# A change to a kernel

A Trainium2 kernel in Tile. Each change is traced through the code before it is run; then its result is given, and at the end why.

## The inputs

From the reference program:

~~~python
D_MODEL = 1024
BATCH = 1
SEQ = 1024
DEPTH = 1
D_MIX = D_MODEL
ATT_HEADS = 8
HEAD_DIM = 64
D_ATT = ATT_HEADS * HEAD_DIM
D_CONV = D_MIX - D_ATT
DILATED_PATTERNS = ((128, 1), (512, 4), (2048, 16))
ROPE_THETA = 500000.0
ROT_DIM = HEAD_DIM // 4
CONV_WIDTH = 31
N_MEM = 256
XATT_HEADS = 4
XATT_HEAD_DIM = D_MODEL // XATT_HEADS
D_FF = 4 * D_MODEL
D_IN = 3 * D_ATT + 2 * D_CONV
EPS = 1e-6
NEG_INF = -1e30
GRID_W = 64
N_ATT_HEADS = 8
ATT_HEAD_DIM = 64
D_ATT_2 = N_ATT_HEADS * ATT_HEAD_DIM
WIN_H_MAX = 8
WIN_W = 16
Q_BLOCK_W = 16
KV_BLOCK_W = Q_BLOCK_W + WIN_W
N_COL_BLOCKS = GRID_W // Q_BLOCK_W
D_REC = D_MODEL
N_REC_BLOCKS = 16
REC_BLOCK = D_REC // N_REC_BLOCKS
CONV_W = 4
LRU_C = 8.0
N_DIR = 2
D_FF_2 = 4 * D_MODEL
D_IN_2 = 3 * D_ATT_2 + 2 * D_REC + 2 * D_MODEL
SPLITS = [int(v) for v in np.cumsum([D_ATT_2, D_ATT_2, D_ATT_2, D_REC, D_REC, D_MODEL])]
_drawn_inputs = setup_inputs
def setup_inputs(seed=0):
    out = dict(first_inputs(seed))
    for name, value in second_inputs(seed + 1).items():
        if name != "x":
            out[name + "_2"] = value
    return out
def setup_inputs(seed=0):
    import zlib
    import numpy as np
    out = dict(_drawn_inputs(seed))
    spreads = {}
    factors = {'norm_mix_g': 4.801,
     'conv_ln_g': 3.589,
     'conv_ln_b': 3.203,
     'norm_x_g': 8.0,
     'norm_mem_g': 8.0,
     'norm_mlp_g': 7.876,
     'rpb_2': 56.895,
     'b_rg_a_2': 28.092,
     'b_rg_i_2': 8.0}
    for name, (base, spread) in spreads.items():
        noise = np.random.default_rng([zlib.crc32(name.encode()), seed]).standard_normal(out[name].shape)
        drawn = base * np.exp(spread * noise) if base else spread * noise
        out[name] = __import__('jax').numpy.asarray(drawn.astype(out[name].dtype))
    for name, factor in factors.items():
        out[name] = (out[name] * factor).astype(out[name].dtype)
    return out
~~~

## The kernel

This version passes the check below. Parts that the changes do not touch are left out, as marked.

~~~python
import math
from collections import deque
from contextlib import ExitStack
import concourse.bass as bass
import concourse.tile as tile
from concourse import mybir
from concourse.masks import make_identity
F32 = mybir.dt.float32
F32R = mybir.dt.float32r
I32 = mybir.dt.int32
BF16 = mybir.dt.bfloat16
AF = mybir.ActivationFunctionType
ALU = mybir.AluOpType
AX = mybir.AxisListType.X
PSUM = bass.MemoryType.PSUM
DRAM = bass.MemoryType.DRAM
P = 128
S = 1024
# ... lines 19 to 26 left out
class Builder:
    def __init__(self, tc, ctx, ins, out):
        self.tc, self.nc, self.i, self.out = tc, tc.nc, ins, out
# ... lines 30 to 36 left out
        self.ps2 = pool("ps2", bufs=2, space=PSUM)
# ... lines 38 to 41 left out
        self.wlo = None
        self.banks = 2
        self.added = {}
        self.bg = deque()
    def nm(self, s="t"):
        self.n += 1
        return f"{s}{self.n}"
    def layout(self, ff):
        self.stage.close()
# ... lines 51 to 63 stand in the diff
            self.rpool = pool("ffr", 2)
            self.wpool2 = pool("ffw1", 4)
            self.prpool = pool("ffp", 3)
        else:
            self.wpool = pool("wsp", NW)
            self.rpool = pool("raw", 2)
            self.wk = pool("wk", 3)
    def pr(self, name="pr"):
        return (self.prpool if self.ff else self.wk).tile([P, 384], F32, tag="pr", name=self.nm(name), bufs=3)
    def slot(self, i, shape=(P, 1024), dt=F32, name="sl"):
        return self.slots.tile(list(shape), dt, tag=f"s{i}", name=self.nm(name))
    def mm(self):
        self.nmm += 1
        tag = ("mm", "pv", "sc")[self.nmm % self.banks] if self.wide else "mm"
        return self.ps2.tile([P, 512], F32, tag=tag, name=self.nm("mm"))
    def pv(self):
        return self.ps2.tile([P, 512], F32, tag="pv", name=self.nm("pv"))
    def sc(self):
        return self.ps2.tile([P, 512], F32, tag="sc", name=self.nm("sc"))
    def tp(self):
        return self.ps2.tile([P, 512], F32, tag="tp", name=self.nm("tp"))
    def t2k(self, shape=(P, 512), dt=F32):
        return self.wk.tile(list(shape), dt, tag="t2k", name=self.nm("t2k"), bufs=12 if self.ff else 4)
    def ev(self, shape=(P, 512), dt=F32):
        return self.wk.tile(list(shape), dt, tag="ev", name=self.nm("ev"), bufs=2)
    def small(self, n=1, tag="s1", bufs=None):
        return self.sm.tile([P, n], F32, tag=f"{tag}_{n}", name=self.nm("sm"), bufs=bufs or (4 if n < 8 else 2))
    def pump(self, us, after=None):
        with ExitStack() if after is None else self.tc.issue_after(after.ins):
            while self.bg and us > 0:
                cost, fn = self.bg.popleft()
# ... lines 95 to 98 left out
    def split(self, hi, lo, src, scale=None, eng=None):
        nc = self.nc
        if scale is None:
            nc.scalar.activation(hi, src, AF.Copy)
            (eng or nc.vector).tensor_tensor(out=lo, in0=src, in1=fp(hi), op=ALU.subtract)
        else:
            nc.scalar.activation(hi, src, AF.Copy, scale=scale)
            nc.vector.scalar_tensor_tensor(
                out=lo, in0=src, scalar=scale, in1=fp(hi), op0=ALU.mult, op1=ALU.subtract
            )
    def wtile(self, shape, dt=F32R, name="w"):
        return self.wpool.tile(list(shape), dt, tag="w", name=self.nm(name))
    def w_s(self, *parts):
        tiles = []
        for hf in range(2):
            raw = self.rpool.tile([P, 4, 256], F32, tag="raw", name=self.nm("raw"))
# ... lines 115 to 123 left out
            self.split(hi, lo, raw, eng=self.wlo)
            tiles.append((hi, lo))
        def get(k, c0, c1):
            hi, lo = tiles[k // 4]
            return hi[:, k % 4, c0:c1], lo[:, k % 4, c0:c1]
        return get
    def w_t(self, w):
        raw = self.rpool.tile([P, 1024], F32, tag="raw", name=self.nm("raw"))
        self.wq.dma_start(out=raw, in_=w)
        hi, lo = self.wtile([P, 1024]), self.wtile([P, 1024])
        self.split(hi, lo, raw)
        return hi, lo
    def mm3(self, ps, pairs):
        nc = self.nc
        n = len(pairs)
        for i, ((sh, sl), (mh, ml)) in enumerate(pairs):
            nc.tensor.matmul(ps, sh, mh, start=(i == 0), stop=False)
            nc.tensor.matmul(ps, sh, ml, start=False, stop=False)
            self.last = nc.tensor.matmul(ps, sl, mh, start=False, stop=(i == n - 1))
    def halves(self, *slots, nk=KT, name="x"):
        n = nk // 2
        res = []
        for s in slots:
            hi = [self.slot(s[q], (P, 2, 512), F32R, name + "h") for q in range(n)]
            lo = [self.slot(s[n + q], (P, 2, 512), F32R, name + "l") for q in range(n)]
            res.append([(hi[k // 2][:, k % 2, :], lo[k // 2][:, k % 2, :]) for k in range(nk)])
        return res
    def gemm_s(self, w, c0, xT, evac, js=(0, 1)):
        nc = self.nc
        if not self.wide and len(js) > 1:
            for j in js:
                self.gemm_s(w, c0, xT, evac, (j,))
            return
        pj = {j: self.mm() for j in js}
        nk = len(xT[0])
        for k in range(nk):
            wh, wl = w(k, c0, c0 + P)
            for q in range(3):
                for j in js:
                    xh, xl = xT[j][k]
                    a, b = ((wh, xh), (wh, xl), (wl, xh))[q]
                    self.last = nc.tensor.matmul(pj[j], a, b, start=(k == 0 and q == 0), stop=(k == nk - 1 and q == 2))
        with self.tc.high_priority(offset=400):
            for j in js:
                evac(j, pj[j])
    def tok(self, xT, t):
        o = (t % 4) * P
        return [tuple(a[:, o : o + P] for a in x) for x in xT[t // 4]]
    def down(self, h, ts, chunk, ws, tok0=0, scale=None):
        part = lambda c, t: c[:, t * P - tok0 : t * P - tok0 + P] if not isinstance(c, list) else c[t // 4][:, t % 4 * P : t % 4 * P + P]
        for t in ts:
            for n in range(2):
                ps = self.mm()
                self.mm3(
                    ps,
                    [
                        ((part(ch, t), part(cl, t)), (wh[:, n * 512 : n * 512 + 512], wl[:, n * 512 : n * 512 + 512]))
                        for (ch, cl), (wh, wl) in zip(chunk, ws)
# ... lines 182 to 184 left out
                if scale is None:
                    self.added[t] = self.nc.vector.tensor_tensor(out=hs, in0=hs, in1=ps, op=ALU.add)
                else:
                    self.added[t] = self.nc.vector.scalar_tensor_tensor(
                        out=hs, in0=ps, scalar=scale[:, t : t + 1], in1=hs, op0=ALU.mult, op1=ALU.add
                    )
    def transposes(self, dst, srcs):
        for i, s in enumerate(srcs):
            self.nc.tensor.transpose(dst[:, i * P : (i + 1) * P], s, self.ident)
    def rsqrt(self, v, n=1):
        nc = self.nc
        r, t, hv = (self.small(8, f"rs{i}", bufs=4)[:, :n] for i in range(3))
        ts = lambda o, a, s1, s2, p0, p1: nc.vector.tensor_scalar(out=o, in0=a, scalar1=s1, scalar2=s2, op0=p0, op1=p1)
        tt = lambda o, a, q: nc.vector.tensor_tensor(out=o, in0=a, in1=q, op=ALU.mult)
# ... lines 199 to 201 left out
        for _ in range(3):
# ... lines 203 to 209 left out
    def mean_sq(self, out, src, junks=None):
        nc = self.nc
        for t, x in enumerate(src):
            junk = junks[t] if junks else self.t2k((P, 1024), BF16)
            nc.scalar.activation(junk, x, AF.Square, accum_out=out[:, t : t + 1])
        nc.vector.tensor_scalar(out=out, in0=out, scalar1=1.0 / D, scalar2=EPS, op0=ALU.mult, op1=ALU.add)
    def rms(self, src, junks=None):
        ms = self.small(8, "ms", bufs=4)[:, : len(src)]
        self.mean_sq(ms, src, junks)
        return self.rsqrt(ms, len(src))
    def to_T(self, srcs, g0, g, xT, ahead=400):
        o = (g0 % 4) * P
        with self.tc.high_priority(offset=ahead):
            for k in range(KT):
                ps = self.sc() if k % 2 else self.tp()
                self.transposes(ps, [y[:, k * P : (k + 1) * P] for y in srcs])
                hi, lo = xT[g0 // 4][k]
                self.split(hi[:, o : o + 256], lo[:, o : o + 256], ps[:, :256], scale=g[:, k : k + 1])
# ... lines 228 to 254 left out
        ps = self.tp()
# ... lines 256 to 313 left out
def mix_part(b):
# ... lines 315 to 329 left out
    xT = b.halves(range(0, 8), range(8, 16))
# ... lines 331 to 387 left out
    for p in range(4):
        w = b.w_s(w_in[:, p * P : p * P + P], w_in[:, 512 + p * P : 512 + p * P + P])
        for half in range(2):
# ... lines 391 to 402 left out
            tt = lambda o, a, c, op: nc.vector.tensor_tensor(out=o, in0=a, in1=c, op=op)
# ... lines 404 to 454 left out
    last = []
# ... lines 456 to 493 left out
def dilated_pair(b, p, masks, result):
# ... lines 495 to 511 left out
    for c in range(4):
        o = vA[c // 2][(c % 2) * 64 : (c % 2) * 64 + 64]
        for t0, n, l0 in ((0, 1, 0), (1, 6, 16), (7, 1, 192)):
            src = bass.AP(vap.tensor, vap.offset + (c * 256 + l0) * 512 + p * P, [[512, 64], [32 * 512, n], [1, P]])
# ... lines 516 to 521 left out
    def unit(hh, kind, t):
# ... lines 523 to 550 left out
        def values(pt, kb):
            if kb == 0 and t % 4 == 0:
                pvs[0] = b.pv().rearrange("p (u n) -> p u n", u=4)
            pv = pvs[0]
            nc.tensor.matmul(pv[:, t % 4, 0:96], pt[:, kb, :], vs[kb][:, vo : vo + 96], start=(kb == 0), stop=(kb == 1))
            if kb == 1 and t % 4 == 3:
                nc.scalar.copy(out=O[kind][:, t - 3 : t + 1, hh, :], in_=pv[:, :, f0 - vo : f0 - vo + 64])
        return scores, values
    attend(b, [unit(hh, kind, t) for hh in range(2) for kind in (1, 0) for t in range(8)], 2, lambda: b.pump(1.2))
    tt = lambda o, a, c, op: nc.vector.tensor_tensor(out=o, in0=a, in1=c, op=op)
# ... lines 561 to 569 left out
    tt(eA, M, nA, ALU.subtract)
    tt(eB, M, nB, ALU.subtract)
# ... lines 572 to 583 left out
    for kind, o_ in enumerate(O):
        wb = wc[:, kind * 16 : kind * 16 + 16].rearrange("p (h t) -> p t h", h=2).unsqueeze(3).broadcast_to([P, 8, 2, 64])
        tt(o_, o_, wb, ALU.mult)
    for j in range(2):
        at = b.t2k()
        ps = b.tp()
# ... lines 590 to 593 left out
        ps = b.tp()
# ... lines 595 to 597 left out
        result(p, j, lambda hi, lo: b.split(v3(hi), v3(lo), at.rearrange("p (c l) -> p l c", c=4)))
def softmax_probs(b, sc, msk, nm, den, n):
    pr = b.pr("pr")[:, :n]
    b.nc.vector.tensor_tensor_reduce(
        out=sc, in0=sc, in1=msk, scale=-1.0, scalar=3e38, op0=ALU.add, op1=ALU.min, accum_out=nm
    )
    b.nc.scalar.activation(pr, sc, AF.Exp, scale=-1.0, bias=nm, accum_out=den)
    return pr
def transposed(b, pr, nb, on_act):
# ... lines 607 to 610 left out
    pt = b.wk.tile([P, 3, P], F32, tag="pt", name=b.nm("pt"), bufs=3)[:, :nb, :]
    src = tp[:, : nb * P].rearrange("p (q n) -> p q n", q=nb)
    if on_act:
        b.nc.scalar.copy(out=pt, in_=src)
    else:
        b.nc.vector.tensor_copy(out=pt, in_=src)
# ... lines 617 to 633 left out
def cross_part(b, h):
    nc, i = b.nc, b.i
    b.banks = 2
    xT = b.halves(range(0, 8), range(8, 16))
    rr = b.rsqrt(b.raw_T(h, b.g_x, xT), NT)
    lru_consts(b)
    pend = None
    for hd in range(4):
# ... lines 642 to 648 left out
        def proj(j):
            xq[j] = tuple(b.slot(24 + (j * 2 + s), (P, 2, 512), F32R, "xq") for s in range(2))
            for m in range(2):
                b.gemm_s(
                    w, m * P, xT, lambda j_, ps: b.split(xq[j_][0][:, m, :], xq[j_][1][:, m, :], ps, scale=0.0625), js=(j,)
                )
                b.drain()
        def soft(j):
            qh, ql = xq[j]
            pTs = [b.tp() for _ in range(2)]
            for t4 in range(4):
# ... lines 660 to 662 left out
                nm, den, rd = b.small(1, "nm"), b.small(1, "den"), b.small(1, "rd")
                r = rr[:, 4 * j + t4 : 4 * j + t4 + 1]
                nc.vector.tensor_reduce(out=nm, in_=sc[:, :256], axis=AX, op=ALU.max, negate=True)
                nc.vector.tensor_tensor(out=nm, in0=nm, in1=r, op=ALU.mult)
                pr = b.pr("pr")[:, :256]
                nc.scalar.activation(pr, sc[:, :256], AF.Exp, scale=r, bias=nm, accum_out=den)
# ... lines 669 to 673 left out
            for kb in range(2):
                hi, lo = b.t2k(dt=F32R), b.t2k(dt=F32R)
                b.split(hi, lo, pTs[kb])
                pT.append((hi, lo))
            return pT
        def values(pT):
            oh, ol = (b.slot(28 + s, (P, 2, 512), F32R, "xo") for s in range(2))
            for m in range(2):
                ps = b.mm()
                b.mm3(ps, [((xv[:, kb, 0, m * P : m * P + P], xv[:, kb, 1, m * P : m * P + P]), pT[kb]) for kb in range(2)])
                b.split(oh[:, m, :], ol[:, m, :], ps)
            return [(oh[:, m, :], ol[:, m, :]) for m in range(2)]
        proj(0)
        p0 = soft(0)
# ... lines 688 to 691 left out
        o0 = values(p0)
        p1 = soft(1)
        b.down(h, range(4), o0, wo, tok0=0)
        pend = (values(p1), wo)
    b.down(h, range(4, 8), *pend, tok0=512)
def ff_part(b, h, g, w_up, w_down, side=()):
    b.layout("up")
    hid = b.dram.tile([32, P, S], F32, name=b.nm("hid_d"))
    h_d = b.dram.tile([S, D], F32, name=b.nm("h_d"))
    ff_up(b, h, g, w_up, hid, h_d, side)
    b.layout("down")
    return ff_down(b, h_d, hid, w_down)
def ff_up(b, h, g, w_up, hid, h_d, side):
# ... lines 705 to 710 stand in the diff
            b.wq.dma_start(
                out=raw[k],
                in_=w_up[k * 512 : (k + 1) * 512, c * 256 : (c + 1) * 256].rearrange("(k p) n -> p k n", p=P),
# ... lines 714 to 724 stand in the diff
        part(5, s1)
        tt(blk(1, 0), blk(0, 0), blk(1, 0), ALU.subtract)
        tt(s1, s1, blk(0, 0), ALU.subtract)
        part(6, s1)
        tt(blk(0, 1), blk(0, 1), s1, ALU.subtract)
        part(3, blk(0, 1))
        part(7, blk(1, 0))
# ... lines 732 to 744 stand in the diff
            if t % 2 == 0:
                ys = [b.slot(12 + t + q, name="xn") for q in range(2)]
                r = b.rms(h[t : t + 2], ys)
            y = ys[t % 2]
            nc.vector.tensor_scalar(out=y, in0=h[t], scalar1=r[:, t % 2 : t % 2 + 1], scalar2=None, op0=ALU.mult)
            nc.gpsimd.dma_start(out=h_d[t * P : (t + 1) * P, :], in_=h[t])
            out.append(y)
        return out
    def turned(xn, k, at):
        r = b.slot(at, (P, 2, 512), name="r")
        for n in range(2):
# ... lines 756 to 758 left out
            nc.scalar.activation(r[:, n], ps, AF.Copy, scale=g[:, kk : kk + 1])
        return r[:, 0], r[:, 1]
    r1 = []
    with b.tc.high_priority(offset=400):
        xn = normed(0)
        for k in range(4):
            r1.append(turned(xn, k, 8 + k))
            xpart(1, k, r1[k][0])
            xpart(2, k, r1[k][1])
# ... lines 768 to 799 stand in the diff
        if opens:
            banks[c, bank] = b.ps2.tile([P, 512], F32, tag={"a": "mm", "b": "pv", "c": "sc"}[bank], name=b.nm("ff"))
        ps = banks[c, bank]
        wh, wl = W[c][i]
        for k in range(4):
            xh, xl = X[i][k]
            for q, (l, r) in enumerate(((wh, xh), (wh, xl), (wl, xh))):
                b.last = nc.tensor.matmul(
                    ps, l[:, k, :], r, start=(opens and k == 0 and q == 0), stop=(k == 3 and q == 2), skip_group_check=True
                )
        with b.tc.high_priority(offset=400):
            if i == 1:
                sums[c, 1] = b.t2k()
                nc.scalar.copy(out=sums[c, 1], in_=ps)
                return
            if i in (5, 6):
# ... lines 816 to 845 stand in the diff
def ff_down(b, h_d, hid, w_down):
    nc = b.nc
    C = 16
    tt = lambda o, x, y, op: nc.vector.tensor_tensor(out=o, in0=x, in1=y, op=op)
    lsrc = lambda i, k, c: hid[2 * c + k, :, i * 512 : (i + 1) * 512]
    rsrc = lambda k, n, c: w_down[(2 * c + k) * P : (2 * c + k + 1) * P, n * 512 : (n + 1) * 512]
    def kept(tile):
        ts = [tile(q) for q in range(C // 2)]
        return [ts[c // 2][:, c % 2, :] for c in range(C)]
    slot = lambda i: b.slot(i, (P, 2, 512), name="keep")
    A = kept(slot)
    B = kept(lambda q: slot(8 + q))
    Z = kept(lambda q: slot(24 + q) if q < 7 else b.keeps[8])
    Y = kept(lambda q: b.keeps[q])
# ... lines 860 to 862 left out
    def dma(dst, src):
        with ExitStack() if state["dma"] is None else b.tc.issue_after(state["dma"].ins):
            state["dma"] = nc.sync.dma_start(out=dst, in_=src)
    def stream(key, src):
        flow[key] = b.xpool.tile([P, 512], F32, tag="x", name=b.nm("x"))
        dma(flow[key], src)
# ... lines 869 to 872 left out
    sub, add = ALU.subtract, ALU.add
    prods = [
        dict(s1=[(0, lambda c: lsrc(0, 0, c))], keep=[(A, lambda c: rsrc(0, 0, c))], left=0, right=A,
             to=((0, 0), (0, 1), (1, 0), (1, 1))),
        dict(keep=[(B, lambda c: lsrc(1, 0, c)), (Z, lambda c: lsrc(1, 1, c)), (Y, lambda c: rsrc(0, 1, c))],
             sums=[(Z, B, Z, add), (A, Y, A, sub)], left=Z, right=A, to=((0, 1), (1, 1))),
        dict(s0=[(1, lambda c: lsrc(0, 0, c)), (2, lambda c: rsrc(1, 1, c))],
             sums=[(B, 1, B, sub), (Y, 2, Y, sub)], left=B, right=Y, to=((1, 0), (1, 1))),
        dict(s0=[(3, lambda c: lsrc(0, 0, c))], keep=[(B, lambda c: rsrc(1, 1, c))],
             sums=[(Z, Z, 3, sub), (A, B, A, sub)], left=Z, right=A, to=((0, 1), (1, 0), (1, 1))),
        dict(keep=[(Y, lambda c: lsrc(0, 1, c))], sums=[(Z, Y, Z, sub)], left=Z, right=B, to=((0, 1),)),
        dict(keep=[(Z, lambda c: rsrc(1, 0, c))], left=Y, right=Z, to=((0, 0),)),
        dict(s1=[(4, lambda c: lsrc(1, 1, c))], sums=[(A, Z, A, sub)], left=4, right=A, to=((1, 0),)),
# ... lines 886 to 889 left out
    def loads(n, what):
        if n < len(steps):
            p, c = steps[n]
            for key, src in p.get(what, ()):
                if what == "keep":
                    dma(key[c], src(c))
                else:
                    stream((key, c), src(c))
    def sums(n):
        if n < len(steps):
            p, c = steps[n]
            for o, x, y, op in p.get("sums", ()):
                tt(at(o, c), at(x, c), at(y, c), op)
    def divide(n):
        if n < len(steps):
            p, c = steps[n]
            res = []
            for s, (x, pool) in enumerate(((p["left"], b.wpool), (p["right"], b.rpool))):
                if n >= len(steps) - LAST:
                    t = last_parts[2 * (len(steps) - 1 - n) + s]
                else:
                    t = pool.tile([P, 2, 512], F32R, tag="part", name=b.nm("part"))
                b.split(t[:, 0], t[:, 1], at(x, c))
                res.append((t[:, 0], t[:, 1]))
# ... lines 914 to 917 left out
    for n in range(-KEEP, len(steps)):
        loads(n + FLOW1, "s1") if n + FLOW1 >= 0 else None
        loads(n + FLOW, "s0") if n + FLOW >= 0 else None
        loads(n + KEEP, "keep") if n + KEEP >= 0 else None
        if 0 <= n < 16:
            residual(n)
        if n + SUM >= 0:
            sums(n + SUM)
        if n >= 0:
            for _ in range(-(-len(pend) // (C - n % C))):
                pend.popleft()()
        if 0 <= n + PART < len(steps) - LAST:
            divide(n + PART)
        if len(steps) - LAST <= n + LAST < len(steps):
# ... lines 932 to 938 stand in the diff
            continue
        p, c = steps[n]
        if c == 0:
            ps = [
                b.ps2.tile([P, 512], F32, tag=(("mm", "tp"), ("sc", "pv"))[n // C % 2][q % 2], name=b.nm("fd")) for q in range(4)
            ]
        def products(n, q, c):
            (lh, ll), (rh, rl) = parts[n]
            sl = slice(q * P, (q + 1) * P)
            for x, (l, r) in enumerate(((lh, rh), (lh, rl), (ll, rh))):
                last = nc.tensor.matmul(ps[q], l[:, sl], r, start=(c == 0 and x == 0), stop=(c == C - 1 and x == 2))
            return last
        if n < len(steps) - LAST:
            with b.tc.issue_after(b.last.ins):
                for q in range(4):
                    last = products(n, q, c)
            b.last = last
        elif n == len(steps) - LAST:
            for q in range(4):
                with b.tc.issue_after(b.last.ins):
                    for m in range(n, len(steps)):
                        last = products(m, q, steps[m][1])
                b.last = last
# ... lines 962 to 967 left out
    b.late = {4 + q: add for q, add in enumerate(pend)}
    return h
def finish(b, t, after):
    if t in b.late:
        with b.tc.high_priority(offset=400), b.tc.issue_after(after.ins):
# ... lines 973 to 975 left out
def final_norm(b, h, g, out):
    nc = b.nc
    last = None
    for t in range(NT):
        finish(b, t, last)
# ... lines 981 to 990 left out
        for n in range(2):
            sl = slice(n * 512, n * 512 + 512)
            last = nc.vector.scalar_tensor_tensor(
# ... lines 994 to 996 left out
def bias_tables(b):
# ... lines 998 to 1002 left out
    pairs = [(n, half, 2 * q) for n in range(3) for half in range(2) for q in range(4)]
# ... lines 1004 to 1012 left out
    def load(k):
        n, half, head = pairs[k]
        if head == 0:
            state["m", k // 4] = b.pr()
            nc.gpsimd.dma_start(out=state["m", k // 4], in_=i["c_maskN"][:, n, half])
        o = rap.offset + head * 544 + 32 - 8 * n + (128 if half else 0)
        state[k] = b.slot(22 + k % 2, (P, 2, 384), name="bt")
        nc.gpsimd.dma_start(out=state[k], in_=bass.AP(rap.tensor, o, [[8 * 544, P], [544, 2], [1, 384]]))
    def add(k):
# ... lines 1022 to 1028 stand in the diff
            if 0 <= q < len(pairs):
                add(q)
    def ahead(k):
        for q in (2 * k, 2 * k + 1):
            if q < len(pairs):
                load(q)
    return [(lambda: None, table)] + [(lambda k=k: step(k), lambda k=k: ahead(k)) for k in range(13)]
def lru_consts(b):
    nc, i, c = b.nc, b.i, b.cpool
# ... lines 1038 to 1043 left out
    ts = lambda o, a, s1, s2, p0, p1: nc.vector.tensor_scalar(out=o, in0=a, scalar1=s1, scalar2=s2, op0=p0, op1=p1)
    tt = lambda o, a, q, op: nc.vector.tensor_tensor(out=o, in0=a, in1=q, op=op)
# ... lines 1046 to 1073 left out
def block2(b, h):
    nc, i = b.nc, b.i
    tt = lambda o, a, q, op: nc.vector.tensor_tensor(out=o, in0=a, in1=q, op=op)
    stt = lambda o, a, s, q, p0, p1: nc.vector.scalar_tensor_tensor(out=o, in0=a, scalar=s, in1=q, op0=p0, op1=p1)
# ... lines 1078 to 1080 left out
    xT = b.halves(range(0, 8))
    last = None
    for g0 in range(0, NT, 4):
        ys = []
        v, rr = (b.small(8, n) for n in ("bv", "br"))
        for q in range(4):
            t = g0 + q
            finish(b, t, last)
            junk = b.t2k((P, 1024), BF16)
            nc.scalar.activation(junk, h[t], AF.Square, accum_out=v[:, q : q + 1])
            last = tt(h[t], h[t], gf, ALU.mult)
            junk = b.t2k((P, 1024), BF16)
# ... lines 1093 to 1095 left out
        r1 = b.rsqrt(v0, 4)
        tt(rr, r1, r1, ALU.mult)
        tt(rr, rr, v1, ALU.mult)
        nc.vector.tensor_scalar(out=v1, in0=rr, scalar1=1.0 / D, scalar2=EPS, op0=ALU.mult, op1=ALU.add)
        tt(rr, b.rsqrt(v1, 4), r1, ALU.mult)
        for q in range(4):
            t = g0 + q
            y = b.slot(12 + t if t < 4 else 22 + t, name="xn")
            last = nc.vector.tensor_scalar(out=y, in0=h[t], scalar1=rr[:, q : q + 1], scalar2=None, op0=ALU.mult)
            nc.scalar.activation(h[t], h[t], AF.Copy, scale=r1[:, q : q + 1])
            nc.scalar.dma_start(out=b.x1_d[t * P : (t + 1) * P, :], in_=h[t])
# ... lines 1107 to 1113 stand in the diff
    b.wlo = nc.gpsimd
    w_in = i["w_in_2"][0]
    b.v2_d = b.dram.tile([S, 512], F32, name="v2_d")
    b.qk2_d = b.dram.tile([4, 4, P, S], F32, name="qk2_d")
    b.th_d = b.dram.tile([16, P, S], F32, name="th_d")
    b.rec_d = b.dram.tile([2, 4, P, 2, 512], F32, name="rec_d")
    b.na_d = b.dram.tile([2, 2, 2, P, 2, 512], F32, name="na_d")
    b.pa_d = b.dram.tile([8, P, S], F32, name="pa_d")
    def v_chunk(n):
# ... lines 1123 to 1125 left out
        for t in range(NT):
            ps = b.mm()
            b.mm3(ps[:, :256], [(x, w(k, 0, 256)) for k, x in enumerate(b.tok(xT, t))])
            st = b.pr("st")[:, :256]
            with b.tc.high_priority(offset=400):
                tt(st, ps[:, :256], bv, ALU.add)
            nc.sync.dma_start(out=b.v2_d[t * P : (t + 1) * P, n * 256 : n * 256 + 256], in_=st)
    def qk_chunk(p):
        w = b.w_s(w_in[:, p * P : p * P + P], w_in[:, 512 + p * P : 512 + p * P + P])
        for isk in range(2):
            def ev(j, ps, isk=isk):
                y, hi, lo = b.t2k(), b.t2k(dt=F32R), b.t2k(dt=F32R)
                if isk:
                    nc.scalar.activation(y, ps, AF.Identity, bias=b.b_in[:, 4 + p : 5 + p])
                else:
                    nc.scalar.activation(
                        y.rearrange("p (n r c) -> p r n c", n=4, r=8), ps.rearrange("p (r n c) -> p r n c", r=8, n=4),
                        AF.Identity, bias=b.bin_q[:, p : p + 1], scale=0.125,
                    )
                b.split(hi, lo, y)
                for s, a in enumerate((hi, lo)):
                    nc.sync.dma_start(out=b.qk2_d[p, 2 * isk + s, :, j * 512 : j * 512 + 512], in_=fp(a))
            b.gemm_s(w, isk * P, xT, ev)
    def gate_chunk(q):
        w = b.w_s(w_in[:, 3584 + q * 256 : 3584 + q * 256 + 256])
        for mm in range(2):
            m = 2 * q + mm
            def ev(j, ps, m=m):
                th = b.ev()
                nc.scalar.activation(th, ps, AF.Tanh, scale=0.5, bias=b.bin_h[:, 28 + m : 29 + m])
                nc.scalar.dma_start(out=b.th_d[m, :, j * 512 : j * 512 + 512], in_=th)
            b.gemm_s(w, mm * P, xT, ev)
    GC = math.sqrt(2.0 / math.pi)
    gy, u, done = {}, {}, set()
    def until(step):
        while step not in done:
            b.bg.popleft()[1]()
    ws = {}
    def y_chunk(q, js=(0, 1)):
        if js[0] == 0:
            ws["y", q] = b.w_s(w_in[:, 2560 + q * 256 : 2560 + q * 256 + 256])
        for mm in range(2):
            m = 2 * q + mm
# ... lines 1169 to 1172 left out
            def ev(j, ps, m=m):
                y, y2 = b.t2k(), b.t2k()
# ... lines 1175 to 1180 left out
                nc.scalar.activation(y2, y2, AF.Tanh, scale=GC)
                stt(o, y2, 1.0, y, ALU.add, ALU.mult)
            b.gemm_s(ws["y", q], mm * P, xT, ev, js)
    def u_chunk(q, js=(0, 1)):
        if js[0] == 0:
            ws["u", q] = b.w_s(w_in[:, 1536 + q * 256 : 1536 + q * 256 + 256])
        for mm in range(2):
            m = 2 * q + mm
            if js[0] == 0:
                if m >= 2:
                    until(("conv", m - 2))
                u[m] = b.slot(16 + mm, name="u")
            def ev(j, ps, m=m):
                nc.scalar.activation(u[m][:, j * 512 : j * 512 + 512], ps, AF.Identity, bias=b.b_in[:, 12 + m : 13 + m])
            b.gemm_s(ws["u", q], mm * P, xT, ev, js)
            if js[-1] == 1:
                lru_ops(m)
    def lru_ops(m):
        st = {}
        def conv():
            uc = st["uc"] = b.slot(18 + m % 2, name="uc")
            wc = lambda j: b.conv_w2[:, j * 8 + m : j * 8 + m + 1]
            nc.scalar.activation(uc, u[m], AF.Identity, scale=wc(2), bias=b.conv_b2[:, m : m + 1])
            for j in (1, 0, 3):
                d = j - 2
                lo, hi = max(0, -d), S - max(0, d)
                stt(uc[:, lo:hi], u[m][:, lo + d : hi + d], wc(j), uc[:, lo:hi], ALU.mult, ALU.add)
            uh, ul = st["u"] = b.wtile([P, 1024]), b.wtile([P, 1024])
            b.split(uh, ul, uc)
            raw = b.rpool.tile([P, 4, P], F32, tag="raw", name=b.nm("raw"))
            nc.gpsimd.memset(raw, 0.0)
            for g, n in enumerate(("w_rg_a_2", "w_rg_i_2")):
# ... lines 1213 to 1217 left out
            wh, wl = st["w"] = b.wtile([P, 4, P]), b.wtile([P, 4, P])
            b.split(wh, wl, raw)
        def gates():
            (uh, ul), (wh, wl) = st["u"], st["w"]
            st["A"], st["C"] = {}, {}
            for dr in range(2):
                st["A"][dr] = b.slot(20 + dr, name="lruA")
                st["C"][dr] = b.slot(22 + dr, name="lruC")
                for g, (dst, bias) in enumerate(((st["A"][dr], b.ba_h), (st["C"][dr], b.bi_h))):
                    x = 2 * g + dr
                    for j in range(2):
                        ps = b.mm()
                        sl = slice(j * 512, j * 512 + 512)
                        b.mm3(ps, [((wh[:, x, :], wl[:, x, :]), (uh[:, sl], ul[:, sl]))])
                        nc.scalar.activation(dst[:, sl], ps, AF.Tanh, scale=0.5, bias=bias[:, dr * 8 + m : dr * 8 + m + 1])
            done.add(("conv", m))
        def chain(dr):
            A, C = st["A"][dr], st["C"][dr]
            B = b.slot((28, 30)[dr], name="lruB")
# ... lines 1237 to 1239 left out
            nc.scalar.activation(B, A, AF.Tanh, scale=sp2, bias=sp2)
            nc.scalar.activation(A, A, AF.Exp, scale=sp4n, bias=sp4n)
            nc.vector.tensor_scalar(out=B, in0=B, scalar1=0.0, scalar2=None, op0=ALU.max)
            nc.vector.tensor_scalar(out=A, in0=A, scalar1=0.5, scalar2=0.5, op0=ALU.mult, op1=ALU.add)
            stt(E, B, 1.0, A, ALU.add, ALU.mult)
            stt(E, E, 2.0, A, ALU.subtract, ALU.mult)
            nc.scalar.activation(A, B, AF.Sqrt)
            stt(C, C, 1.0, st["uc"], ALU.add, ALU.mult)
            tt(C, C, E, ALU.mult)
            stt(B, B, 1.0, E, ALU.subtract, ALU.mult)
# ... lines 1250 to 1252 left out
            else:
                view = lambda t: bass.AP(t.tensor, t.offset + S - 1, [list(t.ap[0]), [-1, S]])
            nc.vector.tensor_tensor_scan(
                out=view(A), data0=view(B), data1=view(C), initial=0.0, op0=ALU.mult, op1=ALU.subtract
            )
        def rec():
            A = st["A"]
            tt(A[0], A[0], A[1], ALU.add)
            for j in range(2):
                sl = slice(j * 512, j * 512 + 512)
                r = b.t2k()
                stt(r, A[0][:, sl], 0.5, gy[m][:, sl], ALU.mult, ALU.mult)
                nc.sync.dma_start(out=b.rec_d[j, m // 2, :, m % 2, :], in_=r)
            done.add(("rec", m))
        b.bg.append((4, conv))
        b.bg.append((4, gates))
        b.bg.append((11, lambda: chain(0)))
        b.bg.append((11, lambda: chain(1)))
# ... lines 1271 to 1299 left out
def nbhd_part(b):
    nc, i = b.nc, b.i
    tt = lambda o, a, q, op: nc.vector.tensor_tensor(out=o, in0=a, in1=q, op=op)
# ... lines 1303 to 1305 left out
    for p in range(4):
        V = [b.slot(22 + q, (P, 2, 4, P), name="nV") for q in range(2)]
        for n in range(4):
            for r in range(4):
                src = bass.AP(vap.tensor, vap.offset + (r * 64 + cols[n]) * 512 + p * P, [[512, 32], [4 * 64 * 512, 4], [1, P]])
# ... lines 1311 to 1328 left out
        def unit(hh, half, n, V=V, O=O, pvs=pvs, heads=heads):
# ... lines 1330 to 1342 left out
            def values(pt, kb):
                if kb == 0 and n == 0:
                    pvs[0] = b.pv().rearrange("p (u n) -> p u n", u=4)
                pv = pvs[0]
# ... lines 1347 to 1361 left out
        for half in range(2):
            ps = b.tp()
            b.transposes(ps, [O[:, half * 4 + n].rearrange("p h d -> p (h d)") for n in range(4)])
            src = ps.rearrange("p (n r c) -> p r n c", n=4, r=8)
# ... lines 1366 to 1380 left out
def natt_part(b):
    nc, i = b.nc, b.i
    att = load_halves(b, (24, 25, 26, 27), (28, 29, 22, 23), 4, b.na_d, "na")
    for q in range(4):
        raw = b.rpool.tile([P, 4, 256], F32, tag="raw", name=b.nm("raw"))
        b.wq.dma_start(out=raw, in_=i["w_att_o_2"][0, :, q * 256 : q * 256 + 256].rearrange("(k p) n -> p k n", p=P))
        wh, wl = b.wtile([P, 4, 256]), b.wtile([P, 4, 256])
        b.split(wh, wl, raw)
        w = lambda k, c0, c1: (wh[:, k, c0:c1], wl[:, k, c0:c1])
        for mm in range(2):
# ... lines 1391 to 1414 left out
        for mm in range(2):
# ... lines 1416 to 1438 left out
def build(tc, ins, out, stop=None):
# ... lines 1440 to 1519 left out
~~~

## The check

Each version is built for the chip and then run in the instruction-level simulator with its race detector on. The run must end, and the outputs must be finite and agree with the reference within bounds. A version can fail by a data race, a semaphore race, a deadlock, NaN or inf, wrong values, a read of memory that it has not written, or a refusal by the build. The simulator fills memory that was never written with NaN and refuses most reads of bytes that still belong to an earlier tile. Tile gives a tile its slot at its first write; tiles of one tag take their slots in the order in which the code first writes them, while other ready work may be reordered; a deadlock over slots is found when the kernel is built.

## Change 1, to the kernel above

~~~diff
--- before.py
+++ after.py
@@ -51,13 +51,11 @@
         pool = lambda name, bufs: self.stage.enter_context(self.tc.tile_pool(name=name, bufs=bufs, reuse_waits="tile"))
         self.ff = ff
         if ff == "down":
-            self.kpool = [pool("ffd0", 1)]
-            self.keeps = [self.kpool[0].tile([P, 2, 512], F32, tag=f"k{q}", name=self.nm("keep")) for q in range(2)]
+            self.kpool = pool("ffd", 1)
+            self.keeps = [self.kpool.tile([P, 2, 512], F32, tag=f"k{q}", name=self.nm("keep")) for q in range(9)]
+            self.rpool = pool("ffr", 3)
+            self.xpool = pool("ffx", 8)
             self.wpool = pool("ffw", 3)
-            self.xpool = pool("ffx", 8)
-            self.rpool = pool("ffr", 3)
-            self.kpool.append(pool("ffd1", 1))
-            self.keeps += [self.kpool[1].tile([P, 2, 512], F32, tag=f"k{q}", name=self.nm("keep")) for q in range(2, 9)]
         elif ff:
             self.wk = pool("ffk", 12)
             self.wpool = pool("ffw0", 6)
@@ -705,6 +703,8 @@
     nc = b.nc
     side = deque(side)
     tt = lambda o, x, y, op: nc.vector.tensor_tensor(out=o, in0=x, in1=y, op=op)
+    stt = lambda o, x, c, y, p0, p1: nc.vector.scalar_tensor_tensor(out=o, in0=x, scalar=c, in1=y, op0=p0, op1=p1)
+    PLAIN = 2
     def weights(c):
         raw = [b.rpool.tile([P, 4, 256], F32, tag="raw", name=b.nm("wr")) for _ in range(2)]
         for k in range(2):
@@ -714,11 +714,16 @@
             )
         blk = lambda f, k: raw[k][:, :, f * P : (f + 1) * P]
         L = {}
-        def part(i, src):
-            t = (b.wpool2 if i in (1, 2, 5) else b.wpool).tile([P, 2, 4, P], F32R, tag="w", name=b.nm("w"))
+        def part(i, src, pool=None):
+            t = (pool or (b.wpool2 if i in (1, 2, 5) else b.wpool)).tile([P, 2, 4, P], F32R, tag="w", name=b.nm("w"))
             b.split(t[:, 0], t[:, 1], src)
             L[i] = t[:, 0], t[:, 1]
-        s1 = b.t2k((P, 4, P)) if c else b.slot(30, (P, 4, P), name="s")
+        if c < PLAIN:
+            for k in range(2):
+                for f in range(2):
+                    part((f, k), blk(f, k), (b.wpool2, b.wpool)[c])
+            return L
+        s1 = b.t2k((P, 4, P))
         part(1, blk(0, 0))
         part(2, blk(0, 1))
         tt(s1, blk(1, 0), blk(1, 1), ALU.add)
@@ -732,13 +737,17 @@
         part(4, blk(1, 1))
         return L
     W = {0: weights(0)}
-    r2at = (28, 29, 30, 20)
-    tags = {1: range(0, 4), 2: range(4, 8), 3: range(8, 12), 5: range(12, 16), 6: range(24, 28), 7: range(16, 20), 4: r2at}
+    tags = {
+        1: range(0, 4), 2: range(4, 8), 3: range(24, 28), 4: range(8, 12), 5: range(12, 16), 6: (28, 29, 30, 20),
+        7: range(16, 20), "r12": range(12, 16),
+    }
     X = {i: [None] * 4 for i in tags}
+    def xout(i, k):
+        t = b.slot(tags[i][k], (P, 2, 512), F32R, "x")
+        X[i][k] = t[:, 0], t[:, 1]
+        return X[i][k]
     def xpart(i, k, src):
-        t = b.slot(tags[i][k], (P, 2, 512), F32R, "x")
-        b.split(t[:, 0], t[:, 1], src)
-        X[i][k] = t[:, 0], t[:, 1]
+        b.split(*xout(i, k), src)
     def normed(t0):
         out = []
         for t in range(t0, t0 + 4):
@@ -768,32 +777,56 @@
     def second():
         with b.tc.high_priority(offset=400):
             xn = normed(4)
-            pairs = [b.slot(21 + q, (P, 2, 512), name="t") for q in range(2)]
-            t1 = [pairs[k // 2][:, k % 2] for k in range(4)]
-            t23 = []
+            pair = lambda q: b.slot(q, (P, 2, 512), name="t")
+            t1 = [t[:, q] for t in (pair(21), pair(22)) for q in range(2)]
+            t23 = pair(23)
+            t2 = [t23[:, 0], t23[:, 1], b.t2k(), b.t2k()]
             for k in range(4):
                 gs = [g[:, k + 4 * n : k + 4 * n + 1] for n in range(2)]
                 ps = b.tp(), b.sc()
                 for n in range(2):
                     b.transposes(ps[n], [y[:, (k + 4 * n) * P : (k + 4 * n + 1) * P] for y in xn])
-                t23.append(b.slot(r2at[k], (P, 2, 512), name="t"))
-                t2 = t23[k][:, 0]
-                nc.vector.scalar_tensor_tensor(out=t1[k], in0=ps[0], scalar=gs[0], in1=r1[k][0], op0=ALU.mult, op1=ALU.subtract)
-                nc.vector.scalar_tensor_tensor(out=t2, in0=ps[1], scalar=gs[1], in1=t1[k], op0=ALU.mult, op1=ALU.subtract)
-                nc.scalar.activation(t23[k][:, 1], ps[1], AF.Copy, scale=gs[1])
+                for n, i in enumerate(("r12", 3)):
+                    b.split(*xout(i, k), ps[n], scale=gs[n])
+                stt(t1[k], ps[0], gs[0], r1[k][0], ALU.mult, ALU.subtract)
+                stt(t2[k], ps[1], gs[1], t1[k], ALU.mult, ALU.subtract)
+        return t1, t2
+    def third(t1, t2):
+        with b.tc.high_priority(offset=200):
+            for k in range(4):
                 xpart(5, k, t1[k])
             for k in range(4):
-                xpart(6, k, t23[k][:, 0])
+                xpart(6, k, t2[k])
             for k in range(4):
-                tt(t1[k], t23[k][:, 0], r1[k][0], ALU.subtract)
+                tt(t1[k], t2[k], r1[k][0], ALU.subtract)
                 xpart(7, k, t1[k])
             for k in range(4):
-                tt(t1[k], r1[k][1], t23[k][:, 0], ALU.subtract)
+                tt(t2[k], r1[k][1], t2[k], ALU.subtract)
             for k in range(4):
-                xpart(3, k, t23[k][:, 1])
-            for k in range(4):
-                xpart(4, k, t1[k])
+                xpart(4, k, t2[k])
     banks, sums, stored = {}, {}, []
+    def send(c, f, j, o):
+        stored.append(nc.gpsimd.dma_start(out=hid[2 * c + f, :, j * 512 : (j + 1) * 512], in_=o))
+    def square(c, f, j, ps):
+        o = b.t2k()
+        nc.scalar.activation(o, ps, AF.Relu)
+        last = tt(o, o, o, ALU.mult)
+        send(c, f, j, o)
+        return last
+    def plain(c, j, ks, ps):
+        for k in ks:
+            x = X[((1, 2), ("r12", 3))[j][k]]
+            for f in range(2):
+                wh, wl = W[c][f, k]
+                for q in range(4):
+                    xh, xl = x[q]
+                    for n, (l, r) in enumerate(((wh, xh), (wh, xl), (wl, xh))):
+                        b.last = nc.tensor.matmul(
+                            ps[f], l[:, q, :], r, start=(k == 0 and q == 0 and n == 0), stop=(k == 1 and q == 3 and n == 2)
+                        )
+                if k == 1:
+                    with b.tc.high_priority(offset=400):
+                        square(c, f, j, ps[f])
     def product(c, i):
         bank = {1: "a", 2: "a", 5: "b", 3: "b", 6: "c", 7: "c", 4: "c"}[i]
         opens = i in (1, 5, 6)
@@ -816,30 +849,41 @@
                 sums[c, i] = b.t2k()
                 tt(sums[c, i], ps, sums[c, 1], ALU.add)
                 return
+            f, j = {2: (0, 0), 3: (0, 1), 7: (1, 1), 4: (1, 0)}[i]
+            if i == 2:
+                return square(c, f, j, ps)
             o = b.t2k()
-            if i == 2:
-                nc.scalar.activation(o, ps, AF.Relu)
-                tt(o, o, o, ALU.mult)
-            else:
-                tt(o, ps, sums[c, {3: 6, 7: 5, 4: 1}[i]], ALU.add)
-                nc.vector.scalar_tensor_tensor(out=o, in0=o, scalar=0.0, in1=o, op0=ALU.max, op1=ALU.mult)
-            f, j = {2: (0, 0), 3: (0, 1), 7: (1, 1), 4: (1, 0)}[i]
-            stored.append(nc.gpsimd.dma_start(out=hid[2 * c + f, :, j * 512 : (j + 1) * 512], in_=o))
+            tt(o, ps, sums[c, {3: 6, 7: 5, 4: 1}[i]], ALU.add)
+            last = stt(o, o, 0.0, o, ALU.max, ALU.mult)
+            send(c, f, j, o)
+            return last
     W[1] = weights(1)
-    order = [(c, i) for i in (1, 2, 5, 6, 7, 3) for c in (0, 1)] + [(0, 4)]
-    for c in range(2, 15):
+    pair = lambda: [b.ps2.tile([P, 512], F32, tag=t, name=b.nm("ff")) for t in ("mm", "pv")]
+    for c in range(PLAIN):
+        plain(c, 0, (0, 1), pair())
+    t1, t2 = second()
+    ps = [pair() for _ in range(PLAIN)]
+    for k in range(2):
+        for c in range(PLAIN):
+            plain(c, 1, (k,), ps[c])
+    third(t1, t2)
+    order = [(PLAIN, i) for i in (1, 2, 5, 6, 7, 3)]
+    for c in range(PLAIN + 1, 15):
         order += [(c, 1), (c - 1, 4)] + [(c, i) for i in (5, 6, 2, 3, 7)]
     order += [(15, 1), (14, 4), (15, 2)] + [(15, i) for i in (5, 6, 3, 7, 4)]
     work = None
-    for n, (c, i) in enumerate(order):
-        if n == 4:
-            second()
-        if i == 1 and 1 <= c < 15:
-            W[c + 1] = W.get(c + 1) or weights(c + 1)
-            work = side.popleft() if side else None
-        product(c, i)
-        if work and i in (4, 3):
-            with b.tc.issue_after(stored[-1].ins):
+    W[PLAIN] = weights(PLAIN)
+    if side:
+        with b.tc.issue_after(stored[-1].ins):
+            side.popleft()[1]()
+    for c, i in order:
+        if i == 1 and c < 15:
+            W[c + 1] = weights(c + 1)
+            if side:
+                work = side.popleft()
+        last = product(c, i)
+        if work and i in (2, 3):
+            with b.tc.issue_after(stored[-1].ins), b.tc.issue_after(last.ins):
                 work[i == 3]()
             if i == 3:
                 work = None
@@ -932,7 +976,7 @@
             if not last_parts:
                 last_parts += [b.slot(q, (P, 2, 512), F32R, "part") for q in (24, 25, 30)]
                 last_parts += [
-                    b.kpool[q > 1].tile([P, 2, 512], F32R, tag=f"k{q}", name=b.nm("part")) for q in (0, 1, 8)
+                    b.kpool.tile([P, 2, 512], F32R, tag=f"k{q}", name=b.nm("part")) for q in (0, 1, 8)
                 ]
             divide(n + LAST)
         if n < 0:
@@ -1022,7 +1066,7 @@
         n, half, head = pairs[k]
         t, m = state.pop(k), state["m", k // 4]
         for x in range(2):
-            nc.gpsimd.tensor_tensor(out=t[:, x], in0=t[:, x], in1=m, op=ALU.add)
+            nc.vector.tensor_tensor(out=t[:, x], in0=t[:, x], in1=m, op=ALU.add)
             nc.gpsimd.dma_start(out=b.bias_d[head + x, n, :, half], in_=t[:, x])
     def step(k):
         for q in (2 * k - 2, 2 * k - 1):
@@ -1107,7 +1151,8 @@
             ys.append(y)
         for g in (g0, g0 + 2):
             if g < 4:
-                b.to_T(ys[g : g + 2], g, b.g_ln1, xT)
+                with b.tc.issue_after(b.last.ins):
+                    b.to_T(ys[g : g + 2], g, b.g_ln1, xT)
             else:
                 b.bg.append((0, lambda ys=ys[g - 4 : g - 2], g=g: b.to_T(ys, g, b.g_ln1, xT, 100)))
     xT += b.halves(range(8, 16))
~~~

### Trace

1. Hunks in order.
- layout("down"): one pool `ffd` for keeps k0..k8; pool order becomes ffd, ffr, ffx, ffw.
- ff_up head: adds `stt`, `PLAIN = 2`.
- weights: for c < 2, four plain parts keyed (f,k); c=0 in wpool2 (4 bufs), c=1 in wpool (6 bufs). s1 is always t2k.
- tags: 3 moves to slots 24-27, 4 to 8-11, 6 to (28,29,30,20); "r12" shares 12-15 with 5. Adds `xout`.
- second: splits ps[0] and ps[1] into X["r12"] and X[3]; t1 in slots 21,22; t2 in slot 23 plus two t2k. `third`, `send`, `square`, `plain` are new.
- product and order: plain c=0,1, then Strassen-type products for c=2..15; side work moves.
- last_parts: `b.kpool.tile`.
- bias add: GpSimd to VectorE.
- block2: `to_T` under `issue_after(b.last.ins)`.

2. The down pools. Sizes are unchanged, only the order differs. `b.kpool.tile` with tags k0, k1, k8 matches the single pool. No space sum is needed.

3. Values in `plain`. X[1][q] is g-scaled chunk q of tokens 0-511 and X[2][q] is chunk q+4. X["r12"][q] is ps[0] scaled by gs[0], chunk q of tokens 512-1023, and X[3][q] is chunk q+4. W[c][f,k] is `blk(f,k)`, rows k*512+q*128, column block f. So ps[f] sums over k and q, and goes to `hid[2c+f, :, j*512:]`. All four (f,j) blocks for c=0,1 are written. `start` sits on k=0,q=0,n=0 and `stop` on k=1,q=3,n=2, each ps[f] in its own tile. In the j=1 pass two mm and two pv tiles are live, which equals bufs=2.

4. Values in second and third. t1 = r12 - r11 and t2 = r22 - t1, as before. X5 = t1, X6 = t2, X7 = t2 - r11. X4 = r1[k][1] - t2, computed in place in t2 after X6 and X7 are formed. X3 = g-scaled ps[1], as before. The algebra is unchanged.

5. Are slots free when first written?
- r12 in s12-15: these held xn of normed(0) (`12 + t + q`, t=0,2), fully read by `turned`. normed(4) uses 16-19.
- X3 in s24-27, t1 and t23 in s21-23, X6 in s28-30 and s20: earlier users precede ff_up, apart from h, whose slots are in left-out lines. The passing code used the same set of slot numbers.
- X5 in s12-15 waits for plain j=1, k=0, which needs r12, ps and the weights W[0] and W[1].
- X7 in s16-19 waits for the transposes in `second`.
- X4[k] in s(8+k) waits for r1[k]. Its last readers are `tt(t1[k], t2[k], r1[k][0])` and `tt(t2[k], r1[k][1], t2[k])`, both before `xpart(4, ...)`, and the source is t2, not r1.
No tile waits on its own source.

6. The t2k ring (12 bufs). Two t2 tiles live from `second` until `xpart(4)`. The j=0 squares take four tiles and the j=1 squares four, each freed by its `send`. `third` takes none. weights(2) takes one s1. The peak is below 12.

7. Weight slots. wpool2 holds four W[0] tiles, freed after plain j=1. wpool holds four W[1] tiles, with two free.
- weights(2) writes 1, 2, 5 in wpool2 once W[0] frees, and 6, 3, 7, 4 in wpool, two after W[1] frees. Both releases depend only on plain matmuls, which need nothing from weights(2).
- weights(3), written before product(2,1): wpool2 has one free slot, then needs W2[1] and W2[2], freed by (2,1) and (2,2). wpool has two free slots, then part 7 and part 4 need two of W2's 6, 3, 7, freed by (2,6), (2,7), (2,3).
- Those products need X tiles, W[2] and the evacuations of mm, pv and sc. The evacuations do not depend on weights(3), so with ready work reorderable no slot cycle forms through tag "w".
- Within t2k, s1 of weights(3) is first written by `tt(s1, blk(1,0), blk(1,1), add)`. That needs raw only, and raw frees when W2's part 4 is written, so sums[2,1] is not blocked.
- Middle trip c=8: weights(9) precedes (8,1), (7,4). Part 6 of W9 waits for W7[4], part 3 for W8[6], and so on down the list. W9[4] waits for W8[7]. Each is freed by a product needing only W8 or W7.
- Last trip: c=15 calls no weights.

8. PSUM tags. Bank a for (2,1) takes mm after the j=1 squares release it. Bank c (sc) opens at (2,6) and stays until (2,4). (3,6) takes the second sc buffer after (2,4) in order. (2,7) reads the bank in mid-group and (2,4) accumulates afterwards; Tile orders the same-bank pair.

9. Side work. The list is (noop, table) plus 13 pairs (step k, ahead k), 14 entries.
- The first entry's [1], `table`, runs before the loop; `stored` already holds eight DMAs.
- Then c=2..14 pop 13 entries, so all are consumed.
- Per c, work[0] runs at i==2 and work[1] at i==3. In c=2 the order is 1,2,5,6,7,3; later it is 5,6,2,3,7. So 2 precedes 3 in both.
- c=2: step(0) touches q=-2,-1, nothing; ahead(0) loads 0,1. c=3: step(1) adds 0,1. c=14: step(12) adds 22,23; ahead(12) loads nothing.
- `last` is not None for i=2 (`return square(...)`) and i=3.
- With an empty `side`, `work` stays None.

10. The bt tiles use s22 and s23, which t1[2:4] and t23 hold until `third` ends. `third` is traced before ahead(0) and needs nothing from it, so the load waits and proceeds. The GpSimd queue carries the waiting load behind sends that `third` does not need. The body of `table` is left out.

11. The moved add. Both inputs are SBUF, shapes [P,384], both starting at partition 0, so VectorE is legal and the same-quadrant hang condition does not arise. It is ordered after `last`, a VectorE instruction that does not depend on it. The mask tile `state["m", k//4]` cycles in 3 pr bufs, one per four pairs.

12. New PSUM operands in second. `split` with scale reads ps on ScalarE, then `scalar_tensor_tensor` with in0 in PSUM and in1 `fp(hi)` in SBUF. Both stt lines have one PSUM tensor input. The Trainium skill, "PSUM — Partial Sum Buffer", allows VectorE at most one PSUM tensor input, and that holds. ScalarE and VectorE reads of one bank are serialised by Tile.

13. block2. `b.last` is the final TensorE matmul of ff_down. The transposes for g=0,2 queue behind it. Those matmuls do not depend on the transposes. In the last ff_down step the tp and sc banks are released by the late adds, traced through `finish` for t≥4. Each tag has two buffers, and the previous step's pair is a different tag pair, so each of tp and sc has at most one tile held late and one buffer cycles. `b.last` is not reassigned by `transposes`, so both groups share the same anchor.

14. Weighing. No certain fault appears in values, operands or unwritten reads. The remaining risk is a slot deadlock at build, from the weight rings in step 7 or the reuse of s22 and s23. The riskiest new access is X4 written into r1's slots s8-11, closed by `tt(t2[k], r1[k][1], t2[k], ALU.subtract)` preceding `xpart(4, k, t2[k])`. The forecast is a pass.

Verdict before the run: it passes the check (chance of passing: 77 in 100).

### Result

The version passed the check. It also gave the right result on a Trainium2 chip.

## Why change 1 passed

A near version produced NaN or inf:

~~~text
NonfiniteError: bias_d_8478 has 49152 nan elements, 50%
~~~

From that version to this one:

~~~diff
--- before.py
+++ after.py
@@ -874,4 +874,7 @@
     work = None
     W[PLAIN] = weights(PLAIN)
+    if side:
+        with b.tc.issue_after(stored[-1].ins):
+            side.popleft()[1]()
     for c, i in order:
         if i == 1 and c < 15:
~~~

The weakest place is the schedule of `side`. `bias_tables` returns 1 + 13 = 14 entries: `(lambda: None, table)`, then `step(k)` with `ahead(k)` for k = 0..12. With `PLAIN = 2`, `order` has `i == 1 and c < 15` only for c = 2..14, 13 pops. The block `if side: ... side.popleft()[1]()` before the loop takes the first entry and runs `table`, so c = 14 reaches `step(12)`. `pairs` has 3 × 2 × 4 = 24 entries, and `step(12)` does `add(22)` and `add(23)`: n = 2, half = 1, heads 4 and 6, each writing `bias_d[head + x, n, :, half]` for x = 0, 1.

The near version lacks that block. c = 2 pops `table`, c = 14 pops k = 11, and `step(12)` never runs. Four blocks of 128 × 384 floats stay unwritten, for heads 4 to 7, and the simulator's NaN fill remains in `bias_d`. The message's 49152 is 128 × 384, one block; at 50% the checked view holds 98304 elements, likely both halves for one head and n = 2. The reader and the shape of `bias_d`, and the call that passes this list as `side`, are left out.

The deciding rule comes from the code: pops must equal the entries of `side`. On a chip the near version would likely add stale DRAM as bias (not run).

The trace in hindsight. Step 9 decided it: 14 entries, one popped before the loop, 13 at c = 2..14, `step(12)` adding pairs 22 and 23. Step 7 is false from "Part 6 of W9 waits for W7[4]" to "W9[4] waits for W8[7]": wpool has 6 bufs and four parts per c in the order 6, 3, 7, 4, so W9[6] takes W7[7]'s slot, W9[3] takes W7[4]'s, W9[7] takes W8[6]'s and W9[4] takes W8[3]'s; the products that free these slots need nothing from W9, so the conclusion stands. Step 13 is false at "at most one tile held late and one buffer cycles": the four `ps` tiles of a product take two tags by `q % 2`, so the last of the seven printed products holds both mm and both tp buffers, and no sc buffer, until its adds run. Step 5's "same set of slot numbers" holds for s23 only through the bt tiles of `side`; the old `second` took s21 and s22 for its pairs. Steps 5, 10 and 13 rested on left-out lines: h's slots, `table`, the late adds. The pass settles the slot-deadlock doubts over the weight rings and s22, s23.

To carry over. When a change shortens a loop that pops queued side work, count the queue's entries against the pops that remain, and trace which DRAM writes the last entry performs.
